# A change to a kernel

A Trainium2 kernel in Tile. Each change is traced through the code before it is run; then its result is given, and at the end why.

## The inputs

From the reference program:

~~~python
D_MODEL = 1024
BATCH = 1
SEQ = 512
DEPTH = 2
HEAD_DIM = 64
N_Q_HEADS = 8
N_KV_HEADS = 2
GQA_GROUP = N_Q_HEADS // N_KV_HEADS
ATTN_WIDTH = N_Q_HEADS * HEAD_DIM
KV_WIDTH = N_KV_HEADS * HEAD_DIM
N_CONV_GROUPS = 8
CONV_WIDTH = N_CONV_GROUPS * HEAD_DIM
MIX_WIDTH = ATTN_WIDTH + CONV_WIDTH
CONV_K = 3
WINDOW = 128
BLOCK = 128
D_FF = 2816
NORM_EPS = 1e-6
Q_END = ATTN_WIDTH
K_END = Q_END + KV_WIDTH
V_END = K_END + KV_WIDTH
CB_END = V_END + CONV_WIDTH
CC_END = CB_END + CONV_WIDTH
CH_END = CC_END + CONV_WIDTH
IN_WIDTH = CH_END
kernel_name = "hybrid_macaron_swa_shortconv"
_drawn_inputs = setup_inputs
def setup_inputs(seed: int = 0) -> dict:
    key = jax.random.key(seed)
    ks = jax.random.split(key, 20)
    f32 = jnp.float32
    def w(k, shape, fan_in):
        return jax.random.normal(k, shape, f32) * (fan_in ** -0.5)
    def gain(k, shape):
        return 1.0 + 0.05 * jax.random.normal(k, shape, f32)
    return {
        "x": jax.random.normal(ks[0], (BATCH, SEQ, D_MODEL), f32),
        "ffn1_norm": gain(ks[1], (DEPTH, D_MODEL)),
        "ffn1_wg": w(ks[2], (DEPTH, D_MODEL, D_FF), D_MODEL),
        "ffn1_wu": w(ks[3], (DEPTH, D_MODEL, D_FF), D_MODEL),
        "ffn1_wd": w(ks[4], (DEPTH, D_FF, D_MODEL), D_FF),
        "mix_norm": gain(ks[5], (DEPTH, D_MODEL)),
        "w_in": w(ks[6], (DEPTH, D_MODEL, IN_WIDTH), D_MODEL),
        "conv_w": w(ks[7], (DEPTH, CONV_K, CONV_WIDTH), CONV_K),
        "attn_sink": 0.5 * jax.random.normal(ks[8], (DEPTH, N_Q_HEADS), f32),
        "w_out": w(ks[9], (DEPTH, MIX_WIDTH, D_MODEL), MIX_WIDTH),
        "ffn2_norm": gain(ks[10], (DEPTH, D_MODEL)),
        "ffn2_wg": w(ks[11], (DEPTH, D_MODEL, D_FF), D_MODEL),
        "ffn2_wu": w(ks[12], (DEPTH, D_MODEL, D_FF), D_MODEL),
        "ffn2_wd": w(ks[13], (DEPTH, D_FF, D_MODEL), D_FF),
        "final_norm": gain(ks[14], (D_MODEL,)),
    }
def setup_inputs(seed=0):
    import zlib
    import numpy as np
    out = dict(_drawn_inputs(seed))
    spreads = {}
    factors = {'attn_sink': 5.274}
    for name, (base, spread) in spreads.items():
        noise = np.random.default_rng([zlib.crc32(name.encode()), seed]).standard_normal(out[name].shape)
        drawn = base * np.exp(spread * noise) if base else spread * noise
        out[name] = __import__('jax').numpy.asarray(drawn.astype(out[name].dtype))
    for name, factor in factors.items():
        out[name] = (out[name] * factor).astype(out[name].dtype)
    return out
~~~

## The kernel

This version passes the check below. Parts that the changes do not touch are left out, as marked.

~~~python
from contextlib import ExitStack, nullcontext
import concourse.bass as bass
import concourse.tile as tile
from concourse import mybir
from concourse.masks import make_identity
from concourse._compat import with_exitstack
F32 = mybir.dt.float32
F32R = mybir.dt.float32r
BF16 = mybir.dt.bfloat16
I32 = mybir.dt.int32
AF = mybir.ActivationFunctionType
ALU = mybir.AluOpType
P = 128
D = 1024
S = 512
DEPTH = 2
HD = 64
NH = 8
NKV = 2
FF = 2816
KC = D // P
NT = S // P
EPS = 1e-6
FAR = -3.0e38
H = S // 2
FIRST = (
# ... lines 27 to 29 left out
INNER = (
# ... lines 31 to 33 left out
LAST = INNER[:-1] + (("d", (8, 9, 10)),)
FORMS = ("a11", "a12", "s2", "s3", "s1", "a22", "s4")
EARLY = ("a11", "a12", "s3", "s2", "a22", "s1", "s4")
SCORES_AT = (5, 6, 7, 8, 9, 10, 12, 13)
TURN_AT = (6, 7, 8, 10, 11, 12, 14, 15)
VALUES_AT = (7, 8, 9, 11, 12, 13, 15, 16)
WARM = 3
XT_TAGS = ("sc", "aux", "aux", "mm", "sc", "sc", "aux", "aux")
OPEN = 3
SPLIT_AHEAD = 2
LOAD_AHEAD = 4
CHAINS = (
# ... lines 46 to 48 left out
SHARES = (
# ... lines 50 to 52 left out
CHAINS_EARLY = (
# ... lines 54 to 56 left out
SHARES_EARLY = (
# ... lines 58 to 60 left out
ENDS_EARLY = ((1, (0, 0)), (4, (1, 0)), (5, (1, 1)), (6, (0, 1)))
# ... lines 62 to 81 left out
):
    nc = tc.nc
    pe, act, dve = (mybir.EngineType.PE, mybir.EngineType.Activation, mybir.EngineType.DVE)
    const = ctx.enter_context(tc.tile_pool(name="const", bufs=1))
    xpool = ctx.enter_context(tc.tile_pool(name="xpool", bufs=1))
    wpool = ctx.enter_context(tc.tile_pool(name="wpool", bufs=1))
    work = ctx.enter_context(tc.tile_pool(name="work", bufs=1))
    ps = ctx.enter_context(tc.tile_pool(name="ps", bufs=1, space=bass.MemoryType.PSUM))
    def psum(tag, shape, name):
        return ps.tile(shape, F32, tag=tag, bufs={"mm": 4, "sc": 2, "aux": 2}[tag], name=name)
    def g2(name, dt=F32, shape=(P, S)):
        return work.tile(list(shape), dt, tag="g2", bufs=14, name=name)
    def g8(name, dt=F32R, shape=(P, 2, 2, S)):
        return work.tile(list(shape), dt, tag="g8", bufs=4, name=name)
    def parts_of(name):
        t = g8(name)
        return t[:, 0], t[:, 1]
    def stock(name, dt=F32, shape=(P, KC, P)):
        return wpool.tile(list(shape), dt, tag="raw", bufs=8, name=name)
    def both(name, dt=F32R, shape=(P, 2, KC // 2, H)):
        t = xpool.tile(list(shape), dt, tag="xf", bufs=8, name=name)
        return t[:, 0], t[:, 1]
    def small(name, n=NT, dt=F32):
        return work.tile([P, n], dt, tag="small", bufs=16, name=name)
    def f32(ap):
        return ap.bitcast(F32)
    zero = const.tile([P, S], BF16, name="zero")
    nc.vector.memset(zero, 0.0)
    idle = psum("sc", [P, S], "idle")
    def spin(n, into=idle):
        for _ in range(n):
            nc.tensor.matmul(into, zero[:, :P], zero, start=True, stop=True)
    spin(WARM)
    NROW = KC + 24
    rows = [work.tile([n, P], F32, tag=f"rows{n}", bufs=1, name=f"rows{n}") for n in (KC, NROW - KC)]
    sink = const.tile([P, DEPTH * NH], F32, name="sink")
    def load_rest():
        nc.sync.dma_start(rows[1], conv_w.rearrange("l k (c p) -> (l k c) p", p=P))
        nc.sync.dma_start(sink, attn_sink.rearrange("l h -> (l h)").partition_broadcast(P))
    ident = const.tile([P, P], F32, name="ident")
    make_identity(nc, ident)
    ones = const.tile([P, P], F32, name="ones")
    nc.gpsimd.memset(ones, 1.0)
    ones_r = const.tile([P, P], F32R, name="ones_r")
    nc.gpsimd.tensor_copy(ones_r, ones)
    par = const.tile([P, NROW], F32, name="par")
    def turn_rows(i):
        n = rows[i].shape[0]
        rp = psum("aux", [P, n], f"par_ps{i}")
        nc.tensor.transpose(rp, rows[i], ident[:n, :n])
        nc.scalar.copy(par[:, KC * i : KC * i + n], rp)
    def conv_of(l, k, c):
        at = KC + 12 * l + 4 * k + c
        return par[:, at : at + 1]
# ... lines 136 to 139 left out
    def add_unit(*unit):
        units.append(unit)
        return len(units) - 1
    def rows_of(src, k0, kc, col, wide):
        return src[k0 * P : (k0 + kc) * P, col : col + wide].rearrange("(k p) n -> p k n", p=P)
    def load(r, n, a, b):
        src, k0, _, col, wide = units[n][0]
        nc.sync.dma_start(r[:, a:b, :], rows_of(src, k0 + a, b - a, col, wide))
    def need_raw(u):
        while state["raw"] <= min(u, len(units) - 1):
            n = state["raw"]
            _, _, kc, _, wide = units[n][0]
            r = stock(f"raw_{n}", shape=(P, kc, wide))
            if n >= OPEN:
                load(r, n, 0, kc)
            for more in units[n][1:]:
                nc.gpsimd.dma_start(out=r, in_=rows_of(*more), accum_op=ALU.add)
            raw_of[n] = r
            state["raw"] += 1
    def split(hi, lo, raw, eng=nc.vector):
        nc.scalar.copy(hi, raw)
        eng.tensor_sub(lo, raw, f32(hi))
    def split_far(hi, lo, raw):
        nc.scalar.activation(lo, raw, AF.Copy, scale=-1.0)
        nc.scalar.copy(hi, raw)
        return nc.gpsimd.dma_start(out=f32(lo), in_=raw, accum_op=ALU.add)
    def need_split(g):
        while state["split"] <= min(g, len(order) - 1):
            n = state["split"]
            u, what = order[n]
            far = what == "far"
            if what in (None, "wide", "far"):
                need_raw(u if far else u + LOAD_AHEAD)
                raw = raw_of.pop(u)
            elif isinstance(what, tuple):
                what, h, how = what
                far = how == "far"
                last = {"a11": 0, "a12": 4, "s2": 2, "s3": 6, "s1": 2, "a22": 8, "s4": 4}[what]
                need_raw(u + h if far else u + max(last, 4) + h + LOAD_AHEAD)
                a11, s1, a12, s3, a22 = (raw_of.get(u + 2 * i + h) for i in range(5))
                if what == "s2":
                    late = state["late"] if h else None
                    with tc.issue_after(late) if late else nullcontext():
                        nc.vector.tensor_add(a11, a11, s1)
                raw = {"a11": a11, "a12": a12, "s2": a11, "s3": s3, "s1": s1, "a22": a22, "s4": a12}[what]
            else:
                need_raw(u + 4 + LOAD_AHEAD)
                a11, a12, s1, s3, a22 = (raw_of.get(u + i) for i in range(5))
                if what == "s2":
                    nc.vector.tensor_add(a11, a11, s1)
                if what == "s4":
                    nc.vector.tensor_add(a11, a11, a12)
                raw = {"a11": a11, "a12": a12, "s2": a11, "s3": s3, "s1": s1, "a22": a22, "s4": a11}[what]
                if what == FORMS[-1]:
                    for i in range(5):
                        del raw_of[u + i]
            shape = list(raw.shape)
            hi = wpool.tile(shape, F32R, tag="wh", bufs=3, name=f"wh_{n}")
            lo = wpool.tile(shape, F32R, tag="wl", bufs=3, name=f"wl_{n}")
            if far:
                sent = split_far(hi, lo, raw)
            else:
                split(hi, lo, raw)
            if isinstance(order[n][1], tuple):
                early = how == "early"
                if what == "s2" if early else what == "s3":
                    if how:
                        nc.gpsimd.dma_start(out=a12, in_=a11, accum_op=ALU.add)
                    else:
                        nc.vector.tensor_add(a12, a12, a11)
                done = {
                    "s2": (0,) if early else (),
                    "s3": (3,) if early else (0, 3),
                    "s1": (1,),
                    "a22": (4,),
                    "s4": (2,),
                }.get(what, ())
                for i in done:
                    del raw_of[u + 2 * i + h]
            split_of[n] = (hi, lo)
            state["split"] += 1
            if far:
                with tc.issue_after(sent.ins):
                    need_raw(u + LOAD_AHEAD + (4 + h if isinstance(order[n][1], tuple) else 0))
    def take_split(ahead=SPLIT_AHEAD):
        n = state["group"]
        state["group"] += 1
        need_split(n + ahead)
        return n, *split_of.pop(n)
    def group(rhs, between=None, own=None, order=range(KC), tag="mm"):
        n, hi, lo = own or take_split()
        acc = psum(tag, [P, S], f"acc_{n}")
        order = order[: len(rhs)]
        first, last = order[0], order[-1]
        late = n == OPEN
        for k in order:
            if between:
                between(k, hi, lo)
            nc.tensor.matmul(acc, hi[:, k, :], rhs[k][0], start=k == first, stop=False)
            nc.tensor.matmul(acc, hi[:, k, :], rhs[k][1], start=False, stop=False)
            if not late:
                nc.tensor.matmul(acc, lo[:, k, :], rhs[k][0], start=False, stop=k == last)
        if late:
            for k in order:
                nc.tensor.matmul(acc, lo[:, k, :], rhs[k][0], start=False, stop=k == last)
        return acc
    def down(acts, blocks):
        last = len(blocks) - 1
        def products(acc, t, i, wh, wl):
            tok = slice(t * P, (t + 1) * P)
            ah, al = acts[blocks[i]]
            for k in range(2):
                for n, (a, w) in enumerate(((ah, wh), (al, wh), (ah, wl))):
                    nc.tensor.matmul(
                        acc,
                        a[:, k, tok],
                        w[:, k, :],
                        start=i + k + n == 0,
                        stop=i == last and k == 1 and n == 2,
                    )
        for o in range(2):
            accs = [psum("mm", [P, S], f"down_{state['group']}_{t}") for t in range(NT)]
            if o and last:
                held = [take_split(SPLIT_AHEAD - i)[1:] for i in range(last + 1)]
                ahead = state["group"]
                for t in range(2):
                    for i, w in enumerate(held):
                        products(accs[t], t, i, *w)
                    yield t, o, accs[t]
                for i, w in enumerate(held):
                    for t in range(2, NT):
                        products(accs[t], t, i, *w)
                        if i == last:
                            yield t, o, accs[t]
                    need_split(ahead + i)
                continue
            for i in range(last + 1):
                _, wh, wl = take_split()
                for t in range(NT):
                    products(accs[t], t, i, wh, wl)
                    if i == last:
                        yield t, o, accs[t]
    def plan():
        def plain(wg, wu, b):
            for w in (wg, wu):
                for j in range(2):
                    order.append((add_unit((w, 0, KC, (2 * b + j) * P, P)), None))
        def up(wg, wu, b):
            top, low = ((w, k, KC // 2, 2 * b * P, 2 * P) for w, k in ((wu, 0), (wu, KC // 2)))
            first = (wg, 0, KC // 2, 2 * b * P, 2 * P)
            u = add_unit(first)
            add_unit((wg, KC // 2, KC // 2, 2 * b * P, 2 * P))
            add_unit(top, low)
            add_unit(top, first)
            add_unit(low)
            order.extend((u, what) for what in FORMS)
        def seven(at, how):
            u = len(units)
            for what in (((0, 0),), ((1, 0), (1, 1)), ((0, 1),), ((1, 0), (0, 0)), ((1, 1),)):
                for h in range(2):
                    add_unit(*(at(o, j, h) for o, j in what))
            forms = EARLY if how == "early" else FORMS
            order.extend((u, (what, h, how)) for what in forms for h in range(2))
        def ffn(wg, wu, wd, stages):
            for what, b in stages:
                if what == "p":
                    plain(wg, wu, b)
                if what == "u":
                    up(wg, wu, b)
                if what == "w":
                    seven(
                        lambda o, j, h: ((wg, wu)[o], KC // 2 * j + 2 * h, 2, 2 * b * P, S), None
                    )
                if what == "s":
                    seven(
                        lambda o, j, h: (wd, 2 * b + KC // 2 * j + 2 * h, 2, o * S, S),
                        "early" if (what, b) == stages[-1] else "share",
                    )
                if what != "d":
                    continue
                for half in range(2):
                    for k in b:
                        u = add_unit((wd, 2 * k, 2, half * S, S))
                        if half == 0 or stages is not LAST:
                            order.append((u, "wide"))
        for l in range(DEPTH):
# ... lines 326 to 333 left out
    MIX_COLS = (2, 0, 1, 5, 7, 3, 6, 8, 4)
    plan()
    stream_of = [xpool.tile([P, 2, S], F32, tag=f"x{n}", name=f"x{n}") for n in range(4)]
    def xt(t, o):
        return stream_of[2 * o + t // 2][:, t % 2, :]
    def junk(name):
        return work.tile([P, S], BF16, tag="junk", bufs=1, name=name)
    eps = const.tile([P, 1], F32, name="eps")
    nc.gpsimd.memset(eps, EPS)
    def newton(out, guess, mean):
        nc.vector.tensor_mul(out, guess, guess)
        nc.vector.scalar_tensor_tensor(mean, mean, -0.5, out, op0=ALU.mult, op1=ALU.mult)
        nc.vector.scalar_tensor_tensor(out, mean, 1.5, guess, op0=ALU.add, op1=ALU.mult)
    class First:
        def __init__(self):
            self.h = [None] * KC
            self.inv = None
            self.xs = [g8(f"xs_{n}", F32, (P, KC // 2, S)) for n in range(2)]
        def take(self, c, src):
            g = par[:, c : c + 1]
            if c % 2 == 0:
                self.pair = both(f"h_{c}", shape=(P, 2, 2, S))
            hi, lo = (t[:, c % 2, :] for t in self.pair)
            self.h[c] = (hi, lo)
            nc.scalar.activation(hi, src, AF.Copy, scale=g)
            nc.vector.scalar_tensor_tensor(lo, src, g, f32(hi), op0=ALU.mult, op1=ALU.subtract)
        def groups(self, n, accs):
            accs = list(accs)
            parts = first_parts()
            while len(accs) < n:
                due = len(accs) == OPEN
                accs.append(
                    group(self.h, lambda k, hi, lo: due and k == 4 and self.factors(parts))
                )
            return accs
        def factors(self, parts):
            sp = psum("aux", [P, S], "ssq")
            for n, part in enumerate(parts):
                nc.tensor.matmul(sp, ones_r, part, start=n == 0, stop=n == 1)
            self.inv = g2("inv")
            nc.scalar.copy(self.inv, sp)
        def scale(self):
            for c in range(KC):
                x_ = self.xs[c // 4][:, c % 4, :]
                nc.vector.scalar_tensor_tensor(
                    x_, x_, par[:, c : c + 1], self.inv, op0=ALU.mult, op1=ALU.mult
                )
            self.seven = Seven(self.xs, room_stock, "0")
            self.make, self.forms = self.seven.make, self.seven.forms
    class Norm:
        def __init__(self, i, gain, mixing, tags):
            self.i, self.row, self.mixing, self.tags = i, gain, mixing, list(tags)
            self.ss = small(f"ss_{i}", 2 * NT)
            self.seen = [0, 0]
            if mixing:
                self.h = None
                return
            self.full = None
        def begin(self):
            self.gain = [g2(f"gain_{self.i}_{o}") for o in range(2)]
            for o in range(2):
                nc.sync.dma_start(
                    self.gain[o], self.row[o * S : (o + 1) * S].partition_broadcast(P)
                )
        def rooms(self):
            if self.mixing:
                self.parts = [
                    [
                        xpool.tile([P, KC // 2, S], F32R, tag="xf", bufs=8, name=f"h{n}_{self.i}_{o}")
                        for n in "hl"
                    ]
                    for o in range(2)
                ]
                self.h = [tuple(p[:, k, :] for p in self.parts[o]) for o in range(2) for k in range(4)]
            else:
                full = [g8(f"hf_{self.i}_{o}", F32, (P, KC // 2, S)) for o in range(2)]
                self.full = full
                self.seven = Seven(full, room_g8, f"{self.i}")
                self.make, self.forms = self.seven.make, self.seven.forms
        def __call__(self, t, o):
# ... lines 414 to 419 left out
            if not any(self.seen):
                at = o * NT + t
                nc.scalar.activation(
                    small(f"table_{self.i}", 1), self.ss[:, at : at + 1], AF.Abs_reciprocal_sqrt
                )
            half = t // 2
            self.seen[half] += 1
            if self.seen[half] == 4:
                self.stage(half)
        def stage(self, half):
            i = self.i
            if half == 0:
                self.rooms()
            v, r, y = (small(f"{n}_{i}_{half}", 2) for n in "vry")
            at = 2 * half
            nc.vector.tensor_add(v, self.ss[:, at : at + 2], self.ss[:, NT + at : NT + at + 2])
            nc.scalar.activation(r, v, AF.Abs_reciprocal_sqrt, scale=1.0 / D, bias=eps)
            nc.vector.tensor_scalar(v, v, 1.0 / D, EPS, op0=ALU.mult, op1=ALU.add)
            newton(y, r, v)
            for o in range(2):
                for t in (at, at + 1):
                    self.turn(t, o, y[:, t - at : t - at + 1])
                if half == 0 and not self.mixing:
                    self.make(("b11", "b21")[o])
            if half and not self.mixing:
                self.make("t2")
        def turn(self, t, o, by):
            name = f"{self.i}_{t}_{o}"
            tok = slice(t * P, (t + 1) * P)
            xn = g2(f"xn_{name}")
            nc.vector.scalar_tensor_tensor(
                xn, xt(t, o), by, self.gain[o], op0=ALU.mult, op1=ALU.mult
            )
            tp = psum(self.tags.pop(0), [P, KC // 2, P], f"xt_{name}")
            for j in range(KC // 2):
                nc.tensor.transpose(tp[:, j, :], xn[:, j * P : (j + 1) * P], ident)
            if self.mixing:
                hi, lo = (p[:, :, tok] for p in self.parts[o])
                nc.scalar.copy(hi, tp)
                nc.vector.tensor_sub(lo, tp, f32(hi))
            else:
                (nc.vector.tensor_copy if o else nc.scalar.copy)(self.full[o][:, :, tok], tp)
    class Seven:
        def __init__(self, full, room, name, far=()):
            self.full, self.room, self.name, self.forms, self.sums = full, room, name, {}, None
            self.far = far
        def make(self, *names):
            for what in names:
                if what in self.forms:
                    continue
                hi, lo = both(f"f{what}_{self.name}")
                self.forms[what] = (hi, lo)
                b11, b12, b21, b22 = (
                    self.full[j][:, :, t * H : (t + 1) * H] for j in range(2) for t in range(2)
                )
                if what in ("t2", "t3") and not self.sums:
                    self.sums = self.room(self.name)
                    nc.vector.tensor_sub(self.sums[0], b12, b22)
                if what == "t2":
                    nc.vector.tensor_sub(self.sums[1], self.sums[0], b11)
                if what == "t1":
                    nc.vector.tensor_sub(b12, b11, b12)
                if what == "t4":
                    nc.vector.tensor_add(self.sums[1], self.sums[1], b21)
                src = {"b11": b11, "b21": b21, "b22": b22, "t1": b12}.get(what)
                if src is None:
                    src = self.sums[0 if what == "t3" else 1]
                (split_far if what in self.far else split)(hi, lo, src)
    def room_g8(name):
        t = g8(f"sums_{name}", F32, (P, 2, KC // 2, H))
        return t[:, 0], t[:, 1]
    def room_stock(name):
        return [stock(f"sum{n}_{name}", shape=(P, KC // 2, H)) for n in range(2)]
    def room_form(name):
        return both(f"sums_{name}", F32)
    norm = First()
# ... lines 496 to 499 left out
    def load_x(tp, c0, n, queue=nc.sync):
        half, j = divmod(c0, NT)
        queue.dma_start(
            xin[2 * half + tp][:, :, j * P : (j + n) * P],
            x[0, 2 * tp * P : 2 * (tp + 1) * P, c0 * P : (c0 + n) * P].rearrange(
                "(t p) d -> p t d", p=P
            ),
        )
# ... lines 508 to 528 left out
    def turn_x(c):
        half, j = divmod(c, NT)
        tps[c] = psum(XT_TAGS[c], [P, S], f"xt_{c}")
        for t in range(NT):
            nc.tensor.transpose(
                tps[c][:, t * P : (t + 1) * P],
                xin[2 * half + t // 2][:, t % 2, j * P : (j + 1) * P],
                ident,
            )
    def copy_x(c, eng=nc.vector):
        x_ = norm.xs[c // 4][:, c % 4, :]
        (eng.copy if eng is nc.scalar else eng.tensor_copy)(x_, tps[c])
    def squares(n):
        for t in range(2):
            at = n // 2 * NT + n % 2 * 2 + t
            nc.scalar.activation(
                junk(f"xsq_{n}_{t}"), xin[n][:, t, :], AF.Square, accum_out=s8[:, at : at + 1]
            )
    first = [
        tuple(wpool.tile([P, KC, P], F32R, tag=f"w{p}", bufs=3, name=f"w{p}_{n}") for p in "hl")
# ... lines 549 to 551 left out
    def own(n, a, b):
        hi, lo = first[n]
        split(hi[:, a:b, :], lo[:, a:b, :], (r0, r1, r2)[n][:, a:b, :])
# ... lines 555 to 569 left out
    with tc.manual_schedule(engines={pe, act, dve}):
# ... lines 571 to 634 left out
    bias_f = const.tile([P, NH * P], F32, name="bias")
    bias = bias_f.bitcast(BF16).rearrange("p (h k) -> p h k", h=NH)
    def make_bias():
        di = g2("dist_i", I32, (P, 2 * P))
        nc.gpsimd.iota(di, pattern=[[-1, 2 * P]], base=P, channel_multiplier=1)
        df = g2("dist", F32, (P, 2 * P))
        nc.vector.tensor_copy(df, di)
        m0 = g2("mask0", F32, (P, 2 * P))
        m1 = g2("mask1", F32, (P, 2 * P))
        nc.vector.tensor_scalar(m0, df, 0.0, FAR, op0=ALU.is_lt, op1=ALU.mult)
        nc.vector.tensor_scalar(m1, df, float(P), FAR, op0=ALU.is_ge, op1=ALU.mult)
        nc.vector.tensor_add(m0, m0, m1)
        for h in range(NH):
            nc.vector.scalar_tensor_tensor(
                bias[:, h, :], df, -(2.0 ** -(h + 1)), m0, op0=ALU.mult, op1=ALU.add
            )
    def stream(accs, wh, wl, xh, xl, h, start):
        for u in range(2):
            tok = slice(u * P, (u + 1) * P)
            for k in range(2):
                for i, (x_, w) in enumerate(((xh, wh), (xl, wh), (xh, wl))):
                    nc.tensor.matmul(
                        accs[u],
                        x_[:, 2 * h + k, tok],
                        w[:, k, :],
                        start=start and h + k + i == 0,
                        stop=h + k == 2 and i == 2,
                        skip_group_check=not start,
                    )
    def share(ops, by, between=None, soon=None, after=None):
        accs = {}
        chains, shares = (CHAINS_EARLY, SHARES_EARLY) if after else (CHAINS, SHARES)
        for step, (acc, operand, start) in enumerate(chains):
            ops.make(operand)
            xh, xl = ops.forms[operand]
            if start:
                tag = {"x": "mm", "y": "sc", "w": "aux", "z": "mm"}[acc]
                accs[acc] = [psum(tag, [P, S], f"{acc}_{ops.name}_{m}") for m in range(2)]
            for h in range(2):
                _, wh, wl = take_split()
                stream(accs[acc], wh, wl, xh, xl, h, start)
                if soon:
                    ops.make(*soon.get((step, h), ()))
                if h == 0:
                    continue
                for o, t, sign in shares[step]:
                    for m in range(2):
                        part = xt(2 * t + m, o)
                        nc.vector.scalar_tensor_tensor(
                            part, accs[acc][m], by * sign, part, op0=ALU.mult, op1=ALU.add
                        )
                        if after and (step, (o, t)) in ENDS_EARLY:
                            after(2 * t + m, o)
            if not soon and step < 3:
                ops.make(chains[step + 4][1])
            if between:
                between(step)
    def ahead(ops, at):
        return lambda step: ops.make(*at.get(step, ()))
    def ffn(norm, stages, whole, after=None, late=None):
        acts = {}
        first = stages is FIRST
        def plain(b):
            gates = []
            def gate(acc):
                t = g2(f"gate_{whole}_{b}_{len(gates)}")
                nc.vector.tensor_mul(t, acc, norm.inv)
                nc.scalar.activation(t, t, AF.Silu)
                nc.vector.tensor_mul(t, t, norm.inv)
                gates.append(t)
            hi, lo = parts_of(f"a_{whole}_{b}")
            def up(j, acc):
                t = gates[j]
                nc.vector.tensor_mul(t, acc, t)
                split(hi[:, j, :], lo[:, j, :], t)
# ... lines 710 to 728 left out
        def winograd(b, between):
# ... lines 730 to 735 left out
            def keep(what, m, src):
                if m == 0:
                    kept[what] = g2(f"{what}_{name}", F32, (P, 2, H))
                nc.scalar.copy(kept[what][:, m, :], src)
            for step, (acc, operand, start) in enumerate(CHAINS):
# ... lines 741 to 747 left out
                for m in range(2):
# ... lines 749 to 773 left out
                    if step == 5:
                        nc.vector.tensor_sub(up[:, t1], out, kept["u2"][:, m, :])
                    if step == 6:
                        nc.scalar.activation(gate[:, t2], out, AF.Silu)
                        nc.vector.tensor_mul(up, up, gate)
                        split(hi[:, m, :], lo[:, m, :], up)
                turns(step)
                between(step)
            acts[b] = (hi, lo)
        def winograd2(b, between=None):
            name = f"{whole}_{b}"
            accs = {}
            gates = [g2(f"gate_{name}_{t}") for t in range(NT)]
            ups = [None] * NT
            kept = {}
            def keep(what, u, src):
                kept[what, u] = g2(f"{what}_{name}_{u}")
                nc.scalar.copy(kept[what, u], src)
            for step, (acc, operand, start) in enumerate(CHAINS):
                norm.make(operand)
                xh, xl = norm.forms[operand]
                if start:
                    tag = {"x": "mm", "y": "sc", "w": "aux"}[acc]
                    accs[acc] = [psum(tag, [P, S], f"{acc}_{name}_{u}") for u in range(2)]
                for h in range(2):
                    _, wh, wl = take_split()
                    stream(accs[acc], wh, wl, xh, xl, h, start)
                    for u in range(2):
                        out = accs[acc][u]
                        if h == 0:
                            continue
                        if step == 0:
                            keep("p1", u, out)
# ... lines 807 to 818 left out
                            nc.vector.tensor_sub(ups[u], out, ups[u])
                            nc.vector.tensor_mul(ups[u], ups[u], gates[u])
                        if step == 6:
                            nc.scalar.activation(gates[2 + u], out, AF.Silu)
                            nc.vector.tensor_mul(ups[2 + u], ups[2 + u], gates[2 + u])
                turns(step)
                if not first and step < 4:
                    norm.make(("t3", "t1", "t4", "b22")[step])
                if between:
                    between(step)
            if b in blocks:
                raws[b] = g8(f"raw_a_{name}", F32, (P, KC // 2, S))
            def turn(c, tag="sc"):
                tp = psum(tag, [P, S], f"at_{name}_{c}")
                for t in range(NT):
                    nc.tensor.transpose(
                        tp[:, t * P : (t + 1) * P], ups[t][:, c * P : (c + 1) * P], ident
                    )
                if b in raws:
                    nc.scalar.copy(raws[b][:, c, :], tp)
                    return
                if b + c // 2 not in acts:
                    acts[b + c // 2] = both(f"a_{name}_{c}", shape=(P, 2, 2, S))
                hi, lo = acts[b + c // 2]
                split(hi[:, c % 2, :], lo[:, c % 2, :], tp)
            pending.extend(lambda *tag, c=c: turn(c, *tag) for c in range(NT))
        def shared(b):
            return Seven([raws[b], raws[b + 2]], room_form, f"s_{whole}_{b}")
        def turns(step):
            if step < 2:
                flush()
            if step == 2:
                flush(2, "mm")
        sevens = [b for what, b in stages if what == "s"]
        blocks = [b + j for b in sevens for j in (0, 2)]
        raws = {}
        pending = []
        def flush(n=1, *tag):
            for _ in range(n):
                if pending:
                    pending.pop(0)(*tag)
        for i, (what, b) in enumerate(stages):
# ... lines 861 to 877 left out
            elif what == "s":
                share(then, 0.5, after=after if final else None)
            if what == "p":
                plain(b)
                if b == 0 and late:
                    turn_rows(1)
            if what != "d":
                continue
            if final and not after:
                Finale().down(
                    [(acts[k][0][:, j, :], acts[k][1][:, j, :]) for k in b for j in range(2)]
                )
                return
            for n, (t, o, acc) in enumerate(down(acts, b)):
                if b == (0,):
                    norm.make(*{0: ("t3",), 4: ("t1",)}.get(n, ()))
                nc.vector.scalar_tensor_tensor(
                    xt(t, o), acc, 0.5, xt(t, o), op0=ALU.mult, op1=ALU.add
                )
                flush()
                if final:
                    after(t, o)
            if b == (0,):
                norm.make("t4", "b22")
            if b == (1,) and late:
                late()
    class Finale:
        def __init__(self):
            self.y = [[xt(t, half) for half in range(2)] for t in range(NT)]
            self.w = [[], []]
            self.gain = []
        def widen(self, half, pairs):
            for i in range(pairs):
                if half == 0:
                    _, hi, lo = take_split()
                else:
                    u = len(units) - pairs + i
                    need_raw(u)
                    hi, lo = both(f"ww_{i}", shape=(P, 2, 2, S))
                    split(hi, lo, raw_of.pop(u))
                self.w[half].extend((hi[:, k, :], lo[:, k, :]) for k in range(2))
        def products(self, rhs, half, t, c0, wide):
            acc = psum("mm", [P, wide], f"end_{half}_{t}_{c0}")
            tok = slice(t * P, (t + 1) * P)
            cols = slice(c0, c0 + wide)
            for k, (ah, al) in enumerate(rhs):
                wh, wl = self.w[half][k]
                nc.tensor.matmul(acc, ah[:, tok], wh[:, cols], start=k == 0, stop=False)
                nc.tensor.matmul(acc, ah[:, tok], wl[:, cols], start=False, stop=False)
                nc.tensor.matmul(acc, al[:, tok], wh[:, cols], start=False, stop=k + 1 == len(rhs))
            return acc
        def close(self, acc, half, t, c0, ssq):
            wide = acc.shape[1]
            y = self.y[t][half][:, c0 : c0 + wide]
            nc.vector.scalar_tensor_tensor(y, acc, 0.5, y, op0=ALU.mult, op1=ALU.add)
            sq = junk(f"ysq_{half}_{t}_{c0}")
            nc.scalar.activation(sq[:, :wide], y, AF.Square, accum_out=ssq)
            if half == 0:
                nc.gpsimd.tensor_mul(y, y, self.gain[half][:, c0 : c0 + wide])
        def guess(self, t, ssq, rest):
            r = small(f"r_end{t}", 1)
            nc.scalar.activation(r, ssq, AF.Abs_reciprocal_sqrt, scale=1.0 / D, bias=rest)
            return r
        def mend(self, t, ssq, rest, r):
            v, y = (small(f"{n}_end{t}", 1) for n in "vy")
            nc.vector.scalar_tensor_tensor(v, ssq, 1.0 / D, rest, op0=ALU.mult, op1=ALU.add)
            newton(y, r, v)
            return y
        def root(self, t, ssq, rest):
            return self.mend(t, ssq, rest, self.guess(t, ssq, rest))
        def down(self, rhs):
            for half in range(2):
                gb = g2(f"gain_{half}")
                nc.sync.dma_start(
                    gb, final_norm[half * S : (half + 1) * S].partition_broadcast(P)
                )
                self.gain.append(gb)
            done = small("done", NT)
            self.widen(0, len(rhs) // 2)
            for t in range(NT):
                rest = done[:, t : t + 1]
                acc = self.products(rhs, 0, t, 0, S)
                self.close(acc, 0, t, 0, rest)
                nc.vector.tensor_scalar(rest, rest, 1.0 / D, EPS, op0=ALU.mult, op1=ALU.add)
                if t == 0:
                    self.widen(1, len(rhs) // 2)
            def factor(t, ssq):
                return self.root(t, ssq, done[:, t : t + 1])
            def scale(t, by, h):
                y = self.y[t][h]
                if h:
                    nc.vector.scalar_tensor_tensor(
                        y, y, by, self.gain[h], op0=ALU.mult, op1=ALU.mult
                    )
                else:
                    nc.scalar.activation(y, y, AF.Copy, scale=by)
                cols = slice(h * S, (h + 1) * S)
                queue = nc.scalar if h == 0 and t == NT - 1 else nc.sync
                queue.dma_start(out[0, t * P : (t + 1) * P, cols], y)
            def piece(t, c0, wide):
                ssq = small(f"ssq_end{t}_{c0}", 1)
                self.close(self.products(rhs, 1, t, c0, wide), 1, t, c0, ssq)
                return ssq
            for t in range(NT - 2):
                by = factor(t, piece(t, 0, S))
                for h in (1, 0):
                    scale(t, by, h)
            a, b = NT - 2, NT - 1
            with tc.manual_schedule(engines={act, dve}):
                ssq = piece(a, 0, S)
                early = self.guess(a, ssq, done[:, a : a + 1])
                first = piece(b, 0, H)
                by = self.mend(a, ssq, done[:, a : a + 1], early)
                scale(a, by, 0)
                second = piece(b, H, H)
                scale(a, by, 1)
                rest = done[:, b : b + 1]
                nc.vector.scalar_tensor_tensor(
                    rest, first, 1.0 / D, rest, op0=ALU.mult, op1=ALU.add
                )
                by = self.mend(b, second, rest, self.guess(b, second, rest))
                for h in (1, 0):
                    scale(b, by, h)
    def mix(l, norm, after):
        q = [None] * NH
        mixed = [g8(f"m_{l}_{j}", F32, (P, KC // 2, S)) for j in range(2)]
        ops = Seven(mixed, room_g8, f"m_{l}", far=("t1", "t4", "b22"))
        first = state["group"]
        held = [take_split(SPLIT_AHEAD - j) for j in range(3)]
        kacc, vacc, qacc = opened = [psum("mm", [P, S], f"acc_{n}") for n, _, _ in held]
        for t in range(2):
            tok = slice(t * H, (t + 1) * H)
            for j, (_, hi, lo) in enumerate(held):
                for k in range(KC):
                    xh, xl = (z[:, tok] for z in norm.h[k])
                    for i, (w, x_) in enumerate(((hi, xh), (hi, xl), (lo, xh))):
                        nc.tensor.matmul(
                            opened[j][:, tok],
                            w[:, k, :],
                            x_,
                            start=t + k + i == 0,
                            stop=k == KC - 1 and i == 2,
                            skip_group_check=True,
                        )
                if t:
                    need_split(first + j + 3)
        kh, kl = both(f"k_{l}", shape=(P, 2, NKV, S))
        kh, kl = ([t[:, g, :] for g in range(NKV)] for t in (kh, kl))
        for g in range(NKV):
            own = slice(g * HD, (g + 1) * HD)
            other = slice((1 - g) * HD, (2 - g) * HD)
# ... lines 1029 to 1045 left out
        class Unit:
            def __init__(self, n, g):
                self.n, self.g = n, g
                self.name = f"{l}_{n}_{g}"
                self.lo = 0 if n else P
            def scores(self):
# ... lines 1052 to 1088 left out
                for h in range(4):
                    p = self.p[:, h, lo:]
                    nc.vector.tensor_scalar(p, p, sums[:, h : h + 1], None, op0=ALU.mult)
            def turn(self):
                self.pt = []
                for kb in range(self.lo // P, 2):
                    tp = psum("aux", [P, 4, P], f"pt_{self.name}_{kb}")
                    for h in range(4):
                        nc.tensor.transpose(tp[:, h, :], self.p[:, h, kb * P : (kb + 1) * P], ident)
                    hi = g2(f"ph_{self.name}_{kb}", F32R, (P, 4, P))
                    lo = g2(f"pl_{self.name}_{kb}", F32R, (P, 4, P))
                    nc.scalar.copy(hi, tp)
                    last = nc.vector.tensor_sub(lo, tp, f32(hi))
                    self.pt.append((kb, hi, lo))
                return last
# ... lines 1104 to 1120 left out
        def attend(step):
            done = None
            for at, stage in ((VALUES_AT, "values"), (TURN_AT, "turn"), (SCORES_AT, "scores")):
                if step in at:
                    done = getattr(todo[at.index(step)], stage)() or done
            return done
# ... lines 1127 to 1140 left out
        step = 6
        def product():
            return group(norm.h, own=take_split(SPLIT_AHEAD - 1))
        def go_on():
            nonlocal step
            last = attend(step)
            step += 1
            with tc.issue_after(last.ins) if last else nullcontext():
                need_split(state["group"] - 1 + SPLIT_AHEAD)
        for pair in range(2):
# ... lines 1151 to 1171 left out
            for j in range(2):
                last = nc.vector.tensor_mul(mixed[1][:, 2 * pair + j, :], product(), ys[j])
                go_on()
                if step == 17:
                    ops.make("b11")
        state["late"] = last.ins
        ops.make("b21", "b22")
        after.begin()
        share(ops, 1.0, soon={(0, 1): ("t3",), (1, 0): ("t2",), (1, 1): ("t1", "t4")}, after=after)
        state["late"] = None
    def stages_of(i):
        mixing = i % 3 == 1
        gain = (ffn1_norm, mix_norm, ffn2_norm)[i % 3][i // 3]
        late = ("sc", "sc", "aux", "aux") if mixing else ("mm", "mm", "sc", "sc")
        return Norm(i, gain, mixing, ("aux", "aux", "sc", "sc") + late)
    for l in range(DEPTH):
        n1, n2 = stages_of(3 * l + 1), stages_of(3 * l + 2)
        n3 = stages_of(3 * l + 3) if l + 1 < DEPTH else None
        ffn(norm, INNER if l else FIRST, 2 * l, n1, None if l else make_bias)
        mix(l, n1, n2)
        ffn(n2, INNER if n3 else LAST, 2 * l + 1, n3)
        norm = n3
_INS = [
    "x", "ffn1_norm", "ffn1_wg", "ffn1_wu", "ffn1_wd", "mix_norm", "w_in", "conv_w", "attn_sink",
    "w_out", "ffn2_norm", "ffn2_wg", "ffn2_wu", "ffn2_wd", "final_norm",
]
_OUTS = [((1, 512, 1024), "float32")]
def kernel(**inputs):
# ... lines 1200 to 1206 left out
    for name in _INS:
        a = _np.ascontiguousarray(inputs[name])
        arrays[f"in_{name}_dram"] = a
        args.append(nc.dram_tensor(f"in_{name}_dram", a.shape, _mybir.dt.from_np(a.dtype), kind="ExternalInput").ap())
    for i, (shape, dtype) in enumerate(_OUTS):
        dt = _mybir.dt.from_np(_np.dtype(dtype))
        args.append(nc.dram_tensor(f"out_{i}_dram", shape, dt, kind="ExternalOutput").ap())
# ... lines 1214 to 1218 left out
~~~

## The check

Each version is built for the chip and then run in the instruction-level simulator with its race detector on. The run must end, and the outputs must be finite and agree with the reference within bounds. A version can fail by a data race, a semaphore race, a deadlock, NaN or inf, wrong values, a read of memory that it has not written, or a refusal by the build. The simulator fills memory that was never written with NaN and refuses most reads of bytes that still belong to an earlier tile. Tile gives a tile its slot at its first write; tiles of one tag take their slots in the order in which the code first writes them, while other ready work may be reordered; a deadlock over slots is found when the kernel is built.

## Change 1, to the kernel above

~~~diff
--- before.py
+++ after.py
@@ -177,7 +177,7 @@
                 last = {"a11": 0, "a12": 4, "s2": 2, "s3": 6, "s1": 2, "a22": 8, "s4": 4}[what]
                 need_raw(u + h if far else u + max(last, 4) + h + LOAD_AHEAD)
                 a11, s1, a12, s3, a22 = (raw_of.get(u + 2 * i + h) for i in range(5))
-                if what == "s2":
+                if what == "s2" and how != "light":
                     late = state["late"] if h else None
                     with tc.issue_after(late) if late else nullcontext():
                         nc.vector.tensor_add(a11, a11, s1)
@@ -202,6 +202,8 @@
                 split(hi, lo, raw)
             if isinstance(order[n][1], tuple):
                 early = how == "early"
+                if what == "a11" and how == "light":
+                    nc.gpsimd.dma_start(out=a11, in_=s1, accum_op=ALU.add)
                 if what == "s2" if early else what == "s3":
                     if how:
                         nc.gpsimd.dma_start(out=a12, in_=a11, accum_op=ALU.add)
@@ -243,7 +245,7 @@
             for k in order:
                 nc.tensor.matmul(acc, lo[:, k, :], rhs[k][0], start=False, stop=k == last)
         return acc
-    def down(acts, blocks):
+    def down(acts, blocks, norm=None):
         last = len(blocks) - 1
         def products(acc, t, i, wh, wl):
             tok = slice(t * P, (t + 1) * P)
@@ -271,6 +273,8 @@
                         products(accs[t], t, i, *w)
                         if i == last:
                             yield t, o, accs[t]
+                            if norm:
+                                norm.pull()
                     need_split(ahead + i)
                 continue
             for i in range(last + 1):
@@ -308,7 +312,8 @@
                     up(wg, wu, b)
                 if what == "w":
                     seven(
-                        lambda o, j, h: ((wg, wu)[o], KC // 2 * j + 2 * h, 2, 2 * b * P, S), None
+                        lambda o, j, h: ((wg, wu)[o], KC // 2 * j + 2 * h, 2, 2 * b * P, S),
+                        "light" if b == 0 else None,
                     )
                 if what == "s":
                     seven(
@@ -430,6 +435,7 @@
             i = self.i
             if half == 0:
                 self.rooms()
+                self.waiting = []
             v, r, y = (small(f"{n}_{i}_{half}", 2) for n in "vry")
             at = 2 * half
             nc.vector.tensor_add(v, self.ss[:, at : at + 2], self.ss[:, NT + at : NT + at + 2])
@@ -437,19 +443,33 @@
             nc.vector.tensor_scalar(v, v, 1.0 / D, EPS, op0=ALU.mult, op1=ALU.add)
             newton(y, r, v)
             for o in range(2):
+                xns = []
                 for t in (at, at + 1):
-                    self.turn(t, o, y[:, t - at : t - at + 1])
-                if half == 0 and not self.mixing:
-                    self.make(("b11", "b21")[o])
-            if half and not self.mixing:
+                    xns.append(g2(f"xn_{i}_{t}_{o}"))
+                    nc.vector.scalar_tensor_tensor(
+                        xns[-1],
+                        xt(t, o),
+                        y[:, t - at : t - at + 1],
+                        self.gain[o],
+                        op0=ALU.mult,
+                        op1=ALU.mult,
+                    )
+                self.waiting.append((half, o, xns))
+        def pull(self):
+            if not self.waiting:
+                return
+            half, o, xns = self.waiting.pop(0)
+            for t, xn in enumerate(xns):
+                self.turn(2 * half + t, o, xn)
+            if self.mixing:
+                return
+            if half == 0:
+                self.make(("b11", "b21")[o])
+            elif o:
                 self.make("t2")
-        def turn(self, t, o, by):
+        def turn(self, t, o, xn):
             name = f"{self.i}_{t}_{o}"
             tok = slice(t * P, (t + 1) * P)
-            xn = g2(f"xn_{name}")
-            nc.vector.scalar_tensor_tensor(
-                xn, xt(t, o), by, self.gain[o], op0=ALU.mult, op1=ALU.mult
-            )
             tp = psum(self.tags.pop(0), [P, KC // 2, P], f"xt_{name}")
             for j in range(KC // 2):
                 nc.tensor.transpose(tp[:, j, :], xn[:, j * P : (j + 1) * P], ident)
@@ -648,7 +668,7 @@
             nc.vector.scalar_tensor_tensor(
                 bias[:, h, :], df, -(2.0 ** -(h + 1)), m0, op0=ALU.mult, op1=ALU.add
             )
-    def stream(accs, wh, wl, xh, xl, h, start):
+    def stream(accs, wh, wl, xh, xl, h, start, norm=None):
         for u in range(2):
             tok = slice(u * P, (u + 1) * P)
             for k in range(2):
@@ -661,6 +681,8 @@
                         stop=h + k == 2 and i == 2,
                         skip_group_check=not start,
                     )
+            if norm:
+                norm.pull()
     def share(ops, by, between=None, soon=None, after=None):
         accs = {}
         chains, shares = (CHAINS_EARLY, SHARES_EARLY) if after else (CHAINS, SHARES)
@@ -672,7 +694,7 @@
                 accs[acc] = [psum(tag, [P, S], f"{acc}_{ops.name}_{m}") for m in range(2)]
             for h in range(2):
                 _, wh, wl = take_split()
-                stream(accs[acc], wh, wl, xh, xl, h, start)
+                stream(accs[acc], wh, wl, xh, xl, h, start, after if step == 6 else None)
                 if soon:
                     ops.make(*soon.get((step, h), ()))
                 if h == 0:
@@ -783,6 +805,7 @@
         def winograd2(b, between=None):
             name = f"{whole}_{b}"
             accs = {}
+            fresh = b == 0
             gates = [g2(f"gate_{name}_{t}") for t in range(NT)]
             ups = [None] * NT
             kept = {}
@@ -797,7 +820,7 @@
                     accs[acc] = [psum(tag, [P, S], f"{acc}_{name}_{u}") for u in range(2)]
                 for h in range(2):
                     _, wh, wl = take_split()
-                    stream(accs[acc], wh, wl, xh, xl, h, start)
+                    stream(accs[acc], wh, wl, xh, xl, h, start, norm if fresh and step == 1 else None)
                     for u in range(2):
                         out = accs[acc][u]
                         if h == 0:
@@ -822,8 +845,8 @@
                             nc.scalar.activation(gates[2 + u], out, AF.Silu)
                             nc.vector.tensor_mul(ups[2 + u], ups[2 + u], gates[2 + u])
                 turns(step)
-                if not first and step < 4:
-                    norm.make(("t3", "t1", "t4", "b22")[step])
+                if fresh:
+                    norm.make(*{1: ("t3",), 2: ("t1", "t4"), 3: ("b22",)}.get(step, ()))
                 if between:
                     between(step)
             if b in blocks:
@@ -888,7 +911,7 @@
                     [(acts[k][0][:, j, :], acts[k][1][:, j, :]) for k in b for j in range(2)]
                 )
                 return
-            for n, (t, o, acc) in enumerate(down(acts, b)):
+            for n, (t, o, acc) in enumerate(down(acts, b, after if final else None)):
                 if b == (0,):
                     norm.make(*{0: ("t3",), 4: ("t1",)}.get(n, ()))
                 nc.vector.scalar_tensor_tensor(
@@ -1001,7 +1024,7 @@
     def mix(l, norm, after):
         q = [None] * NH
         mixed = [g8(f"m_{l}_{j}", F32, (P, KC // 2, S)) for j in range(2)]
-        ops = Seven(mixed, room_g8, f"m_{l}", far=("t1", "t4", "b22"))
+        ops = Seven(mixed, room_g8, f"m_{l}", far=("t1", "b22"))
         first = state["group"]
         held = [take_split(SPLIT_AHEAD - j) for j in range(3)]
         kacc, vacc, qacc = opened = [psum("mm", [P, S], f"acc_{n}") for n, _, _ in held]
@@ -1019,6 +1042,8 @@
                             stop=k == KC - 1 and i == 2,
                             skip_group_check=True,
                         )
+                    if t == 0 and (j, k) in ((1, KC - 1), (2, KC // 2 - 1)):
+                        norm.pull()
                 if t:
                     need_split(first + j + 3)
         kh, kl = both(f"k_{l}", shape=(P, 2, NKV, S))
@@ -1184,13 +1209,14 @@
         gain = (ffn1_norm, mix_norm, ffn2_norm)[i % 3][i // 3]
         late = ("sc", "sc", "aux", "aux") if mixing else ("mm", "mm", "sc", "sc")
         return Norm(i, gain, mixing, ("aux", "aux", "sc", "sc") + late)
-    for l in range(DEPTH):
-        n1, n2 = stages_of(3 * l + 1), stages_of(3 * l + 2)
-        n3 = stages_of(3 * l + 3) if l + 1 < DEPTH else None
-        ffn(norm, INNER if l else FIRST, 2 * l, n1, None if l else make_bias)
-        mix(l, n1, n2)
-        ffn(n2, INNER if n3 else LAST, 2 * l + 1, n3)
-        norm = n3
+    with tc.manual_schedule(engines={pe}):
+        for l in range(DEPTH):
+            n1, n2 = stages_of(3 * l + 1), stages_of(3 * l + 2)
+            n3 = stages_of(3 * l + 3) if l + 1 < DEPTH else None
+            ffn(norm, INNER if l else FIRST, 2 * l, n1, None if l else make_bias)
+            mix(l, n1, n2)
+            ffn(n2, INNER if n3 else LAST, 2 * l + 1, n3)
+            norm = n3
 _INS = [
     "x", "ffn1_norm", "ffn1_wg", "ffn1_wu", "ffn1_wd", "mix_norm", "w_in", "conv_w", "attn_sink",
     "w_out", "ffn2_norm", "ffn2_wg", "ffn2_wu", "ffn2_wd", "final_norm",
~~~

### Trace

1. Hunks, in order.
- `need_split`: the DVE `a11 += s1` at `s2` is skipped for "light". After the `a11` split a gpsimd accumulate DMA does it instead. Tag "raw", 8 slots.
- `down(..., norm=None)`: calls `norm.pull()` after t=2 and t=3 of the held branch.
- `plan`: the "w" stage with b=0 gets "light".
- `Norm.stage`: writes `xn` tiles (tag g2, 14 slots) and queues them in `waiting`. `pull` does the transposes (aux/sc/mm banks) and `make`.
- `stream`: an optional `norm.pull()` after each u. `share` passes `after` at step 6, and `winograd2` passes `norm` at step 1 when b=0.
- `winograd2`: forms are made as t3 after step 1, t1 and t4 after step 2, b22 after step 3.
- `mix`: t4 leaves `far`; two pulls are placed in the t=0 pass.
- The main loop is wrapped in `manual_schedule(engines={pe})`.

2. "light" operands at `a11`. With u the first unit and h=0, `need_raw(u + max(0,4) + 0 + 4)` covers units u to u+8. `s1` is `raw_of.get(u+2+h)`, so it exists under that name; its bytes are the load plus its own accumulate. The DMA follows `split(hi, lo, raw)` in code, so it is a write after two reads of `a11`, and a read after writes on `s1`. Tile records both. Both tiles are fp32, in SBUF, with equal shape, and accumulation is issued from gpsimd, which the Trainium skill's DMA page requires. For h=1 the pair is u+1 and u+3, disjoint from h=0.

3. Is the sum added twice or never? At `s2`, `what == "s2" and how != "light"` is false, so `raw = a11` already holds a11+s1: once. At `s3`, `if how:` is now true for "light", so `a12 += a11` moves from DVE to a DMA. `a11` is s2 there, as before, and the arithmetic is the same. "light" is not "early", so `done` for s3 is (0, 3): `a11` lives until then. `FORMS` is used, so a11 precedes s2 and s3.

4. Raw slots. u to u+8 is nine tiles in eight slots, so the load of u+8 waits for the first release at s3, of u or u+6. The new DMA for a11 needs only u and u+2, never u+8. At `a22`, h=0, `need_raw(u+12)` opens the thirteenth tile, which needs five releases. By then u, u+6, u+1, u+7 and s1's u+2 and u+3 have gone, so six are available. Accumulates for later units that sit ahead on the gpsimd queue therefore do not wait for this stage's s4.

5. Does every queued entry get pulled? `stage` pushes (0,0), (0,1), then (1,0), (1,1). In an early `share`, `ENDS_EARLY` ends (o,t) = (0,0) at step 1 and (1,0) at step 4, so `seen[0]` is 4 after step 4. (1,1) at step 5 and (0,1) at step 6 fire stage(1) only after the h=1 stream of step 6. Step 6 gives four pulls: h=0,u=0 takes (0,0), h=0,u=1 takes (0,1), and the two at h=1 find an empty list and return. `waiting` exists, since stage(0) set it. Two entries remain.

6. Consumer with a mixing norm. In `mix`, t=0 reads tokens 0 to 255, which is half 0, written by the two pulls above. The pulls at (j,k) = (1,7) and (2,3) write tokens 256 to 511, read only at t=1. Both precede the first t=1 matmul in code. Tags popped are sc,sc then aux,aux, while `opened` holds three mm banks. No holder of sc or aux is opened by the printed lines at that point.

7. Consumer with a feed-forward norm. `winograd2` with b=0, step 0 uses an operand whose `CHAINS` row is left out. `FORMS` order a11, a12, s2, s3, s1, a22, s4 and the make order fit b11, b21, t2, t3, t1, t4, b22. b11 and b21 are slices `t*H` of half 0, made in the first two pulls. In step 1, h=0, (1,0) and (1,1) are turned and `make("t2")` runs. After step 1 t3 is made, with `sums` present. t1 overwrites b12 only after `sums[0]` was taken. t4 follows t2, so `sums[1]` is b12-b22-b11+b21. The values hold.

8. `down` for the first feed-forward. In the held branch t=0 and t=1 are yielded before the inner loop, and the consumer calls `after(t, o)`, so stage(0) has run by t=2. Resuming after t=2 pulls (0,0), and after t=3 pulls (0,1); `mix` takes the other two. This needs `FIRST` to end in a "d" with several blocks, or in an "s". `FIRST` is left out; a one-block end would leave half 0 unwritten.

9. PE in program order: can a transpose wait for a bank released only by a later matmul? At `share` step 6 the pulled tags are aux,aux and sc,sc, each with two slots. If the step 6 chain were `w` (aux), its two banks would stay held until the h=1 stream, behind the transposes: a cycle. `CHAINS_EARLY` is left out. The tag table gives `"z": "mm"`, while `winograd2` has only x, y, w with `CHAINS`, so z belongs to the early chains. The last chain is likely z, in mm. This is an inference; under it aux and sc are free at step 6.

10. The same question at `winograd2` step 1: tags mm,mm then sc,sc. x holds two mm; the other two come from z, or from the accumulators of `down`, once their final DVE update, earlier in code, ends. sc belongs to y, which fits starting at step 3. `turns(0)` flushes an empty list for b=0. No cycle follows.

11. g2 slots. Four `xn` of half 1, two `p1`, and gains about to retire come to at most eight before step 1's pulls; 14 exist. At share step 4, four `xn` and two gains are live. When stage(1) writes its four, half 0's have been transposed. g8: `hf` is first written in step 6, when every form of `ops` has been issued, so `mixed` and `sums` can retire. xf: the n2 forms b11 and b21 need two slots while only the last operands are live; mixing parts need four, also available.

12. `far=("t1","b22")`: t4 now takes `split`, an ACT copy and a DVE subtract on SBUF tiles, both legal. `state["late"]` is read only at s2 of non-light stages.

13. PE wrapper. It encloses `Finale`, whose inner block names `{act, dve}`; how the two nest is builder behaviour not settled by the printed code. Finale's PE code order has each mm product closed before its bank is needed again: up to four may be open, and each `close` depends only on its own product. In `mix`, in the loop that is printed, each `product()` is consumed by a multiply right after it. Parts of `scores`, `values` and `winograd` are left out.

14. Weighing. No printed line yields a certain fault. The riskiest new access is the pulled transpose into aux at share step 6 under fixed PE order, closed by `"z": "mm"` on the inferred chain. The next is the half 0 read in `mix`, closed by the first two pulls. The forecast is a pass, with deadlock as the main alternative.

Verdict before the run: it passes the check (chance of passing: 69 in 100).

### Result

The version passed the check. It also gave the right result on a Trainium2 chip.

## Why change 1 passed

A near version read memory that it had not written, or went out of bounds:

~~~text
RuntimeError: Attempt to read data for sbuf tensor hf_2_0_4445 (id: 654) accessed memory that's potentially conflicting with
  - raw_a_0_8_1989 (line 95, id: 310)
~~~

From that version to this one:

~~~diff
--- before.py
+++ after.py
@@ -846,6 +846,6 @@
                             nc.vector.tensor_mul(ups[2 + u], ups[2 + u], gates[2 + u])
                 turns(step)
-                if not first and step < 4:
-                    norm.make(("t3", "t1", "t4", "b22")[step])
+                if fresh:
+                    norm.make(*{1: ("t3",), 2: ("t1", "t4"), 3: ("b22",)}.get(step, ()))
                 if between:
                     between(step)
~~~

The change defers the half 1 transposes of a feed-forward norm. `stage` now only computes `xn` and queues it. For n2 the second half of `hf` is written by `norm.pull()` inside `stream`, under `norm if fresh and step == 1`.

`make("t3")` reads that half: with no sums yet, it issues `nc.vector.tensor_sub(self.sums[0], b12, b22)`, where `b12` is the second half of `full[0]`. The new line `norm.make(*{1: ("t3",), 2: ("t1", "t4"), 3: ("b22",)}.get(step, ()))` issues nothing after step 0. In step 1, h=0, the u=0 pull turns (1,0); the u=1 pull turns (1,1) and makes t2. Every reader therefore follows its writers in the code.

The near version keeps `("t3", "t1", "t4", "b22")[step]`, so t3 is made after step 0, before any half 1 pull. The message fits: `hf_2_0` is `full[0]` of n2 in layer 0, and its unwritten half still held bytes of `raw_a_0_8`, an earlier tile of the same tag g8. It does not name the instruction; the `b12` read is the likely one. The rule, that a read must follow in the code the write that fills its bytes, comes from the code together with the message. In the kernel before the change, `stage(1)` called `self.turn` at once, so the same table of forms was safe there.

The trace in hindsight. The forecast was right. Step 7 decided it: both half 1 pulls come in step 1, h=0, and t3 only after step 1. It did not ask what a make after step 0 would read, and step 14 ranked the aux transposes at share step 6 as riskier. Steps 8, 9 and 10 rest on left-out `FIRST`, `CHAINS_EARLY`, `CHAINS` and `INNER`; the z chain in mm is a guess. Step 13's "each `product()` is consumed by a multiply right after it" is printed for one loop only. The result settles the doubts over nested `manual_schedule` and a slot cycle at build, and that the hidden stages leave half 0 written in time.

To carry over. When a change defers the writes of part of a tile, list every later reader of that part, derived forms such as `t3` included, and check that each is issued in the code after the deferred write.
